# A change to a kernel

A Trainium2 kernel in raw Bass. Each change is traced through the code before it is run; then its result is given, and at the end why.

## The inputs

From the reference program:

~~~python
D_MODEL = 1024
BATCH = 1
SEQ = 1024
DEPTH = 2
DEC_BATCH = 8
DEC_SEQ = 1
PAST_LEN = 2048
PAGE_SIZE = 128
N_MIXERS = 2
HEAD_DIM = 64
RWKV_HEADS = D_MODEL // HEAD_DIM
DECAY_LORA = 64
AAA_LORA = 64
GATE_LORA = 128
N_MIX_VEC = 6
ATT_HEADS = D_MODEL // HEAD_DIM
KV_HEADS = 4
GROUP = ATT_HEADS // KV_HEADS
WINDOW = 128
ATT_BLOCK = 128
ROPE_DIM = HEAD_DIM // 4
ROPE_THETA = 500000.0
D_FF = 4 * D_MODEL
N_RWKV = (DEPTH + N_MIXERS - 1) // N_MIXERS
N_ATTN = DEPTH // N_MIXERS
NORM_EPS = 1e-6
LNX_EPS = 64e-5
N_ADA = 6
kernel_name = 'rwkv7_swa_sink_hybrid_decode_step'
~~~

The reference program's inputs, by name, type and shape:

~~~text
x_prompt: float32 [1, 1024, 1024]
x_sample: float32 [8, 1, 1024]
c_prompt: float32 [1, 1024]
c_sample: float32 [8, 1024]
state_wkv: float32 [1, 8, 16, 64, 64]
state_shift: float32 [1, 8, 1024]
cache_k: float32 [1, 8, 128, 4, 64]
cache_v: float32 [1, 8, 128, 4, 64]
norm1_g: float32 [2, 1024]
norm2_g: float32 [2, 1024]
ada_w: float32 [2, 1024, 6144]
ada_b: float32 [2, 6144]
mlp_up: float32 [2, 1024, 4096]
mlp_down: float32 [2, 4096, 1024]
final_g: float32 [1024]
rw_mix: float32 [1, 6, 1024]
rw_wr: float32 [1, 1024, 1024]
rw_wk: float32 [1, 1024, 1024]
rw_wv: float32 [1, 1024, 1024]
rw_wo: float32 [1, 1024, 1024]
rw_w0: float32 [1, 1024]
rw_w1: float32 [1, 1024, 64]
rw_w2: float32 [1, 64, 1024]
rw_a0: float32 [1, 1024]
rw_a1: float32 [1, 1024, 64]
rw_a2: float32 [1, 64, 1024]
rw_g1: float32 [1, 1024, 128]
rw_g2: float32 [1, 128, 1024]
rw_kk: float32 [1, 1024]
rw_ka: float32 [1, 1024]
rw_rk: float32 [1, 16, 64]
rw_lnx_g: float32 [1, 1024]
rw_lnx_b: float32 [1, 1024]
at_wqkv: float32 [1, 1024, 1536]
at_bqkv: float32 [1, 1536]
at_wo: float32 [1, 1024, 1024]
at_sink: float32 [1, 16]
~~~

## The kernel

This version passes the check below. Parts that the changes do not touch are left out, as marked.

~~~python
from contextlib import ExitStack, contextmanager
import numpy as np
import concourse.bass as bass
from concourse import mybir
F32 = mybir.dt.float32
F32R = mybir.dt.float32r
ALU = mybir.AluOpType
ACT = mybir.ActivationFunctionType
AX = mybir.AxisListType.X
D = 1024
DB = D // 128
SEQ = 1024
DEC = 8
NV = 1 + DEC
TOK = SEQ + DEC
NT = 3
TT = TOK // NT
# ... lines 18 to 21 left out
N_ADA = 6
# ... lines 23 to 34 left out
PARAM_AT = {}
# ... lines 36 to 38 left out
        PARAM_AT[_name] = _at
# ... lines 40 to 47 left out
def shape_constants():
# ... lines 49 to 67 left out
    inv = (np.float32(500000.0) ** (-np.arange(8, dtype=np.float32) / np.float32(8))).astype(np.float32)
# ... lines 69 to 76 left out
class Chain:
    def __init__(self, eng, sem, per=0, i=0, base=0):
        self.eng, self.sem, self.n = eng, sem, 0
        self.start = i * per + base
        self.per = per
# ... lines 82 to 85 left out
class Net:
    def semaphore(self, name):
        self.sems.append(self.nc.alloc_semaphore(name=name))
        return self.sems[-1]
@contextmanager
def stage(net):
    net.sems = []
# ... lines 93 to 95 left out
def tiles(ap, n=TT):
    return ap.rearrange("p (n t) -> p n t", t=n)
def blk(ap, i):
    return ap[:, bass.ds(i, 1), :].rearrange("p a n -> p (a n)")
def build(nc, io):
    with ExitStack() as root:
        net = Net()
        net.nc, net.io = nc, io
        def sb(name, shape, dt=F32):
            return root.enter_context(nc.sbuf_tensor(name, shape, dt))
# ... lines 106 to 111 stand in the diff
        net.scratch = scratch
        net.x_saved = scratch("x_saved", [128, DB, TOK])
        net.hx_saved = scratch("hx_saved", [128, DB, 1 + TOK])
        net.sL, net.sLm, net.sA, net.sG, net.sRt, net.sAt, net.sBt, net.sKt, net.sBS, net.sBV = (
            scratch("scr_" + n, [DB, 128, TOK]) for n in ("L", "Lm", "A", "G", "Rt", "At", "Bt", "Kt", "BS", "BV"))
        net.sM = scratch("scr_M", [NCH, DB, 128, C])
        net.sT = scratch("scr_T", [NCH, DB, 128, C])
        net.sV = scratch("scr_V", [TOK, D])
        net.sY = scratch("scr_Y", [TOK, D])
        net.sSmp = scratch("scr_Smp", [6, DEC, D])
# ... lines 122 to 149 left out
        net.X = sb("X", [128, DB, TOK])
# ... lines 151 to 179 left out
def operands(net, ctx, tag, with_weights=True):
    nc = net.nc
    net.HH = ctx.enter_context(nc.sbuf_tensor(f"{tag}_HH", [128, DB, TOK], F32R))
    net.HL = ctx.enter_context(nc.sbuf_tensor(f"{tag}_HL", [128, DB, TOK], F32R))
    if with_weights:
        weights(net, ctx, tag)
def weights(net, ctx, tag):
    nc = net.nc
    net.wraw = ctx.enter_context(nc.sbuf_tensor(f"{tag}_wraw", [128, 2, DB, 128], F32))
    net.wH = ctx.enter_context(nc.sbuf_tensor(f"{tag}_wH", [128, 2, DB, 128], F32R))
    net.wL = ctx.enter_context(nc.sbuf_tensor(f"{tag}_wL", [128, 2, DB, 128], F32R))
# ... lines 191 to 202 stand in the diff
        def sem(name):
            return net.semaphore(name)
# ... lines 205 to 224 stand in the diff
        block = ctx.enter_context(nc.Block())
        turns = [("param", None)] + [("c", i) for i in range(2)] + [("x", (t, h)) for t in range(DB) for h in range(2)] + [("xs", h) for h in range(2)]
        @block.sync
        def _(sp):
            sp.dma_start(net.const[:], io["const_small"]).then_inc(s_const, 16)
            sp.dma_start(crow[0:1, :], io["c_prompt"]).then_inc(s_c, 16)
            sp.dma_start(crow[1:NV, :], io["c_sample"]).then_inc(s_c, 16)
            sp.wait_ge(s_rows0, 1)
            for t, table in enumerate(PARAM_TABLES):
                for name, n in table:
                    at = PARAM_AT[name] - 128 * t
# ... lines 236 to 246 stand in the diff
                pool.dma_start(xrow[:, t, :], io["x_prompt"][0, t * 128:(t + 1) * 128, :]).then_inc(s_x, 16)
            pool.dma_start(xsrow[:], io["x_sample"].rearrange("b o d -> (b o) d")).then_inc(s_x, 16)
        @block.scalar
# ... lines 250 to 258 stand in the diff
                if n >= 2:
                    pe.wait_ge(s_tp_free, n - 1)
                if what == "param":
# ... lines 262 to 268 left out
                elif what == "x":
                    t, h = arg
                    pe.wait_ge(s_x, 16 * (DB + 1))
                    for q in range(4):
                        ins = pe.transpose(bank[:, q, :], xrow[:, t, (4 * h + q) * 128:(4 * h + q + 1) * 128], ident)
                else:
                    for q in range(4):
# ... lines 276 to 297 stand in the diff
            dve.tensor_tensor(crow[:], crow[:], csig[:], ALU.mult).then_inc(s_sil, 1)
            dve.wait_ge(s_sil0, 1)
            for n, (what, arg) in enumerate(turns):
                bank = tp[n % 2]
                dve.wait_ge(s_tp, n + 1)
                if what == "param":
                    dve.tensor_copy(net.param[:].rearrange("p (t n) -> p t n", t=3), bank[:, 0:3, :]).then_inc(s_tp_free, 1)
# ... lines 305 to 311 left out
                    dve.tensor_copy(net.X[:, 4 * h:4 * h + 4, t * 128:(t + 1) * 128], bank[:]).then_inc(s_tp_free, 1)
# ... lines 313 to 337 stand in the diff
class Norm:
    def __init__(self, net, ctx, tag, gain, shift, keep=None, split=True, sq=None, rs=None, ps=None):
        nc = net.nc
        self.net, self.gain, self.shift, self.keep, self.split = net, gain, shift, keep, split
        sem = lambda name: net.semaphore(f"{tag}_{name}")
        self.sq = ctx.enter_context(nc.sbuf_tensor(f"{tag}_sq", [128, 2, TOK], F32)) if sq is None else sq
        self.rs = ctx.enter_context(nc.sbuf_tensor(f"{tag}_rs", [128, TOK], F32)) if rs is None else rs
        self.ps = ctx.enter_context(nc.psum_tensor(f"{tag}_ps", [128, NT, 512], F32)) if ps is None else ps
        self.s_sq, self.s_used, self.s_sum = sem("sq"), sem("sq_used"), sem("sum")
        self.s_mean, self.s_root, self.s_rs = sem("mean"), sem("root"), sem("rs")
        self.s_xn, self.s_h, self.s_hi, self.s_lo = sem("xn"), sem("h"), sem("hi"), sem("lo")
        self.s_smp, self.s_dv = sem("smp"), sem("dv")
    def pe(self, pe):
        ones = c_(self.net, "ones")
        for b in range(DB):
            pe.wait_ge(self.s_sq, b + 1)
# ... lines 354 to 357 left out
        net = self.net
# ... lines 359 to 376 left out
        net = self.net
# ... lines 378 to 401 left out
        net = self.net
# ... lines 403 to 405 left out
class Panels:
    LOW0, DONE0 = 2, 2 * NT
    def __init__(self, net, ctx, tag, cols=128):
        nc = net.nc
        self.net, self.cols = net, cols
        sem = lambda name: net.semaphore(f"{tag}_{name}")
        self.acc = ctx.enter_context(nc.psum_tensor(f"{tag}_acc", [128, NT, 512], F32))
        self.landed = [sem("landed0"), sem("landed1")]
        self.high, self.low = sem("high"), sem("low")
        self.done, self.free = sem("acc_done"), sem("acc_free")
    def load(self, sp, p, s, src):
        sp.wait_ge(self.low, p + 1)
        sp.dma_start(self.net.wraw[:, s, :, 0:self.cols], src).then_inc(self.landed[s], 16)
    def split(self, pool, p, s, i):
        net = self.net
# ... lines 421 to 427 left out
    def multiply(self, pe, p, s, hi, lo, ready=None, free=None):
        net = self.net
# ... lines 430 to 443 left out
    def summed(self, eng, p, n):
        eng.wait_ge(self.done, p * NT + n + 1 + self.DONE0)
def panel_of(w, m):
    return w[:, bass.ds(m, 128)].rearrange("(k p) m -> p k m", p=128)
# ... lines 448 to 452 left out
        ins = dve.scalar_tensor_tensor(out=X[:, a:z], in0=pan.acc[:, n, 0:z - a], scalar=blk(gate, m)[:, 0:1], in1=X[:, a:z], op0=ALU.mult, op1=ALU.add)
# ... lines 454 to 459 left out
    nc, io = net.nc, net.io
# ... lines 461 to 464 left out
        def sb(name, shape, dt=F32):
            return ctx.enter_context(nc.sbuf_tensor(f"mlp{layer}_{name}", shape, dt))
        def sem(name):
            return net.semaphore(f"mlp{layer}_{name}")
# ... lines 469 to 472 left out
        pan = Panels(net, ctx, f"mlp{layer}p")
        s_relu, s_sqr, s_gh, s_gl, s_smp = sem("relu"), sem("sqr"), sem("gh"), sem("gl"), sem("smp")
        s_added = sem("added")
        block = ctx.enter_context(nc.Block())
# ... lines 477 to 535 left out
def row(scratch, b):
    return scratch[bass.ds(b, 1)].rearrange("a p t -> p (a t)")
def stage_norm1_rwkv(net):
    nc, io = net.nc, net.io
    with ExitStack() as ctx:
        norm = Norm(net, ctx, "rn", net.gain[:, 0], mod_part(net, 0, 0), keep=net.hx[:, :, 1:1 + TOK], split=False)
        sem = lambda name: net.semaphore(f"rn_{name}")
        srow = ctx.enter_context(nc.sbuf_tensor("shift_rows", [DEC, D], F32))
        last = ctx.enter_context(nc.sbuf_tensor("last_rows", [NV, D], F32))
        tp = [ctx.enter_context(nc.psum_tensor(f"rn_tp{i}", [128, 4, 128], F32)) for i in range(2)]
        s_in, s_tp, s_prev, s_last, s_out, s_zero = sem("in"), sem("tp"), sem("prev"), sem("last"), sem("out"), sem("zero")
        ident = c_(net, "ident")
        block = ctx.enter_context(nc.Block())
# ... lines 549 to 586 left out
    def __init__(self, net, ctx, tag, which, s_hx=None):
        self.net, self.at, self.s_hx = net, PARAM_AT["rw_mix"] + 8 * which, s_hx
        sem = lambda name: net.semaphore(f"{tag}_{name}")
        self.buf = ctx.enter_context(net.nc.sbuf_tensor(f"{tag}_xm", [128, 2, TOK], F32))
        self.s_d, self.s_xm, self.s_hi, self.s_lo = sem("d"), sem("xm"), sem("hi"), sem("lo")
    def act(self, act):
        for b in range(DB):
            act.wait_ge(self.s_xm, b + 1)
            act.activation(self.net.HH[:, b, :], self.buf[:, b % 2, :], ACT.Copy).then_inc(self.s_hi, 1)
    def dve(self, dve):
        net = self.net
# ... lines 598 to 613 left out
def stage_lora(net, which):
    nc, io = net.nc, net.io
    tag = f"lora_{which}"
    R = {"w": 64, "a": 64, "g": 128}[which]
    first, second = io[f"rw_{which}1"][0], io[f"rw_{which}2"][0]
# ... lines 619 to 621 left out
        def sb(name, shape, dt=F32):
            return ctx.enter_context(nc.sbuf_tensor(f"{tag}_{name}", shape, dt))
        def sem(name):
            return net.semaphore(f"{tag}_{name}")
        mix = Mix(net, ctx, tag, {"w": 1, "a": 4, "g": 5}[which])
        pan = Panels(net, ctx, tag, R)
# ... lines 628 to 632 left out
        ps = ctx.enter_context(nc.psum_tensor(f"{tag}_ps", [128, NT, 512], F32))
        s_w2, s_in, s_ps, s_ps_free = sem("w2"), sem("inner"), sem("ps"), sem("ps_free")
        s_out, s_dv, s_ready = sem("sig"), sem("dv"), sem("ready")
        s_stored = [sem("stored0"), sem("stored1")]
        block = ctx.enter_context(nc.Block())
# ... lines 638 to 701 left out
def stage_r(net):
    nc, io = net.nc, net.io
    with ExitStack() as ctx:
        def sb(name, shape, dt=F32):
            return ctx.enter_context(nc.sbuf_tensor(f"r_{name}", shape, dt))
        def sem(name):
            return net.semaphore(f"r_{name}")
        mix = Mix(net, ctx, "r", 0)
        pan = Panels(net, ctx, "rp")
        L, Rt = sb("L", [128, 2, TOK]), sb("Rt", [128, 2, TOK])
        s_L, s_P, s_Rt, s_st = [sem("L0"), sem("L1")], sem("P"), sem("Rt"), [sem("st0"), sem("st1")]
        block = ctx.enter_context(nc.Block())
# ... lines 714 to 743 left out
        def _(dve):
# ... lines 745 to 751 left out
            with dve.Fori(0, DB // 2) as j:
                for s in range(2):
                    dve.wait_ge(s_P, j * 2 + s + 1)
                    dve.wait_ge(s_st[s], j * 16 + 16)
                    for n in range(NT):
# ... lines 757 to 759 left out
                        ins.then_inc(pan.free, 1)
                    dve.wait_ge(pan.free, (j * 2 + s) * NT + 2 * NT)
                    dve.sem_inc(s_Rt, 1)
def stage_k(net):
    nc, io = net.nc, net.io
    with ExitStack() as ctx:
        def sb(name, shape, dt=F32):
# ... lines 767 to 780 stand in the diff
        s_M, s_Mev, s_Mst = sem("M"), sem("Mev"), sem("Mst")
# ... lines 782 to 788 stand in the diff
        DV = 8
        block = ctx.enter_context(nc.Block())
        def col(name, b):
            at = PARAM_AT[name]
            return net.param[:, bass.ds(b + at, 1)]
        @block.sync
        def _(sp):
            def body(b, s, i):
                pan.load(sp, b, s, panel_of(w, b * 128))
                sp.wait_ge(s_out, b + 1)
                sp.wait_ge(s_M, b + 1)
                sp.wait_ge(s_st[s], i * 48 + 48)
                for buf, src in ((A, net.sA), (L, net.sL), (Lm, net.sLm), (Rt, net.sRt)):
                    sp.dma_start(buf[:, s, :], row(src, b)).then_inc(s_ld[s], 16)
            around(sp, body)
        @block.gpsimd
        def _(pool):
            with pool.Fori(0, DB // 2) as j:
                for s in range(2):
# ... lines 808 to 818 stand in the diff
                pe.wait_ge(s_Mev, b + 1)
# ... lines 820 to 825 left out
            def squares(b):
# ... lines 827 to 881 stand in the diff
                for dst, src in ((net.sAt, Lm[:, s, :]), (net.sBt, A[:, s, :]), (net.sKt, am[:])):
                    act.dma_start(row(dst, b), src).then_inc(s_st[s], 16)
# ... lines 884 to 891 left out
        def _(dve):
            dve.sem_inc(pan.low, pan.LOW0)
# ... lines 894 to 900 stand in the diff
            dve.sem_inc(s_Mst, 16)
# ... lines 902 to 904 left out
            dve.tensor_scalar(omka[:], ka, -1.0, 1.0, ALU.mult, ALU.add).then_inc(s_dv, 1)
            at = CONST_AT["lt"]
            lt = net.const[:, at:at + C].unsqueeze(1).to_broadcast([128, NCH, C])
            def mask_systems(b):
# ... lines 909 to 921 stand in the diff
                ch.link(dve.tensor_scalar(k[:], k[:], col("rw_kk", b), 1024.0, ALU.mult, ALU.mult))
                if not (isinstance(b, int) and b == 0):
# ... lines 924 to 935 stand in the diff
                assert ch.n == DV
            around(dve, body)
            mask_systems(DB - 1)
def around(eng, body):
    body(0, 0, 0)
    with eng.Fori(0, DB // 2 - 1) as i:
        body(i * 2 + 1, 1, i)
        body(i * 2 + 2, 0, i + 1)
    body(DB - 1, 1, DB // 2 - 1)
def stage_v(net):
    nc, io = net.nc, net.io
    with ExitStack() as ctx:
        def sb(name, shape, dt=F32):
            return ctx.enter_context(nc.sbuf_tensor(f"v_{name}", shape, dt))
        def sem(name):
            return net.semaphore(f"v_{name}")
        with ExitStack() as mctx:
            net.hx = mctx.enter_context(nc.sbuf_tensor("hx_again", [128, DB, 1 + TOK], F32))
            s_hx = [sem(f"hx{b}") for b in range(DB)]
            mix = Mix(net, mctx, "v", 3, s_hx)
# ... lines 956 to 962 left out
        pan = Panels(net, ctx, "vp")
        v, bs = sb("v", [128, 2, TOK]), sb("bs", [128, 2, TOK])
        tok, stok = sb("tok", [128, 2, 4, 128]), sb("stok", [DEC, 128])
        Z, tmp = sb("Z", [128, 2, C * C]), sb("tmp", [128, 2, 1024])
# ... lines 967 to 972 stand in the diff
        systems = lambda t: t.rearrange("(g c) b (r s) t -> g (c b r) (s t)", g=2, r=2)
        block = ctx.enter_context(nc.Block())
        @block.sync
# ... lines 976 to 987 stand in the diff
                sp.dma_start(systems(net.sT)[g], Z[:, g, :]).then_inc(s_zst, 16)
            sp.wait_ge(s_zst, 32)
        @block.gpsimd
        def _(pool):
            def product(b, s, i):
                pool.wait_ge(s_v, b * NT + NT)
                pool.wait_ge(s_bs[s], i * 16 + 16)
                pool.tensor_tensor(bs[:, s, :], bs[:, s, :], v[:, s, :], ALU.mult).then_inc(s_bv, 1)
            def body(b, s, i):
                pan.split(pool, b, s, i)
                if not (isinstance(b, int) and b == 0):
                    product(b - 1, 1 - s, i + s - 1)
# ... lines 1000 to 1002 left out
        def _(pe):
            def turn(b, s):
                pe.wait_ge(s_v, b * NT + NT)
                for h in range(2):
                    pe.wait_ge(s_tev, b * 3 + h + 1)
                    for q in range(4):
                        t = (4 * h + q) * 128
                        ins = pe.transpose(tb[h][:, q, :], v[:, s, t:t + 128], ident)
# ... lines 1011 to 1021 stand in the diff
            def out(b):
                act.wait_ge(s_vst, b * 48 + 48)
                for h in range(2):
                    act.wait_ge(s_t, b * 3 + h + 1)
                    act.activation(tok[:, h], tb[h][:], ACT.Copy).then_inc(s_tev, 1)
                act.wait_ge(s_t, b * 3 + 3)
                act.activation(stok[:], tb[2][0:DEC, 0, :], ACT.Copy).then_inc(s_tev, 1)
# ... lines 1029 to 1031 left out
                    act.dma_start(cols[512 * h:512 * h + 512].rearrange("(q p) c -> p q c", p=128), tok[:, h]).then_inc(s_vst, 16)
                act.dma_start(cols[SEQ:TOK], stok[:]).then_inc(s_vst, 16)
# ... lines 1034 to 1040 stand in the diff
                for n in range(NT):
                    t = slice(n * TT, (n + 1) * TT)
                    pan.summed(act, b, n)
# ... lines 1044 to 1057 stand in the diff
            for s in range(2):
                act.wait_ge(s_bvst[s], 16 * (DB // 2) + 16)
        @block.vector
        def _(dve):
            dve.sem_inc(pan.low, pan.LOW0)
            dve.sem_inc(pan.done, pan.DONE0)
# ... lines 1064 to 1069 stand in the diff
            n = 0
            for s in range(1, C - 1):
                for g in range(2):
# ... lines 1073 to 1077 left out
                    dve.tensor_tensor(p, z[:, 0:s, s:s + 1].to_broadcast(shape), z[:, s:s + 1, s + 1:C].to_broadcast(shape), ALU.mult).then_inc(s_z, 1)
                    n += 1
                for g in range(2):
# ... lines 1081 to 1083 left out
                    dve.wait_ge(s_z, n - 1)
# ... lines 1085 to 1090 stand in the diff
        def sb(name, shape, dt=F32):
            return ctx.enter_context(nc.sbuf_tensor(f"step_{name}", shape, dt))
        def sem(name):
            return net.semaphore(f"step_{name}")
# ... lines 1095 to 1097 left out
        S, tmp = sb("S", [128, HD, HD]), sb("tmp", [128, HD, HD])
        sa, y = sb("sa", [128, HD]), sb("y", [128, HD])
        tb = [ctx.enter_context(nc.psum_tensor(f"step_tb{i}", [128, 4, 128], F32)) for i in range(2)]
        s_in, s_S, s_t, s_tev, s_rows, s_vec, s_dv, s_out = sem("in"), sem("S"), sem("t"), sem("tev"), sem("rows"), sem("vec"), sem("dv"), sem("out")
        ident = c_(net, "ident")
        block = ctx.enter_context(nc.Block())
# ... lines 1104 to 1135 left out
        def _(dve):
            ch = Chain(dve, s_dv)
            At, Rt, Bt, Kt, P, V = (vec[:, i, :] for i in range(6))
# ... lines 1139 to 1153 left out
def stage_scan(net):
    nc, io = net.nc, net.io
    Q = DB // 2
    BODY = 4
    with ExitStack() as ctx:
        def sb(name, shape, dt=F32):
            return ctx.enter_context(nc.sbuf_tensor(f"c_{name}", shape, dt))
        def sem(name):
            return net.semaphore(f"c_{name}")
# ... lines 1163 to 1165 left out
        V = sb("V", [128, 2, 2, DB, 128])
        G = sb("G", [128, 2, DB, 5, C])
        S, U, SA = sb("S", [128, DB, 128]), sb("U", [128, DB, 128]), sb("SA", [128, DB, 128])
# ... lines 1169 to 1179 left out
        s_T, s_Tev, s_out = sem("T"), sem("Tev"), sem("out")
        ident = c_(net, "ident")
# ... lines 1182 to 1186 left out
        block = ctx.enter_context(nc.Block())
# ... lines 1188 to 1376 left out
    def __init__(self, net, ctx, tag, w, gate):
        self.net, self.w, self.gate = net, w, gate
        self.pan = Panels(net, ctx, tag)
        self.smp = ctx.enter_context(net.nc.sbuf_tensor(f"{tag}_smp", [128, DEC], F32))
        self.s_smp = net.semaphore(f"{tag}_smp")
# ... lines 1382 to 1385 left out
    def load(self, sp, j, s):
        self.pan.load(sp, j * 2 + s, s, panel_of(self.w, j * 256 + s * 128))
# ... lines 1388 to 1391 left out
    def pe(self, pe, ready=None):
# ... lines 1393 to 1399 left out
    def dve(self, dve):
        with dve.Fori(0, DB // 2) as j:
            for s in range(2):
                m = j * 2 + s
                add_gated(dve, self.net, self.pan, m, m, self.gate, self.smp[:], self.pan.free, self.s_smp, m)
def stage_rwkv_out(net):
    nc, io = net.nc, net.io
    with ExitStack() as ctx:
        def sb(name, shape, dt=F32):
            return ctx.enter_context(nc.sbuf_tensor(f"o_{name}", shape, dt))
        def sem(name):
            return net.semaphore(f"o_{name}")
        proj = Project(net, ctx, "op", io["rw_wo"][0], mod_part(net, 0, 2))
        rows, sq = sb("rows", [128, 2, D]), sb("sq", [128, D])
# ... lines 1414 to 1418 left out
        s_var, s_dv = sem("var"), sem("dv")
        s_bg, s_aff, s_u, s_hi, s_lo = [sem("bg0"), sem("bg1")], sem("aff"), sem("u"), sem("hi"), sem("lo")
        ident = c_(net, "ident")
        TILES = SEQ // 128
        LINKS = 7
        block = ctx.enter_context(nc.Block())
# ... lines 1425 to 1431 left out
            def load(t, s, i, n):
                sp.wait_ge(s_t, t * 2 + 2)
                sp.dma_start(rows[0:n, s, :], net.sY[bass.ds(t * 128, n)]).then_inc(s_y[s], 16)
# ... lines 1435 to 1466 left out
            def body(t, s, i, n):
                act.wait_ge(s_var, t + 1)
                act.activation(var[0:n], var[0:n], ACT.Sqrt).then_inc(s_root, 1)
                for h in range(2):
                    act.wait_ge(s_t, t * 2 + h + 5)
                    act.activation(yc[:, 4 * h:4 * h + 4, bass.ds(t * 128, n)], tb[2 * s + h][:, :, 0:n], ACT.Copy).then_inc(s_tev, 1)
# ... lines 1473 to 1519 left out
    nc, io = net.nc, net.io
    with ExitStack() as ctx:
        def sb(name, shape, dt=F32):
            return ctx.enter_context(nc.sbuf_tensor(f"q_{name}", shape, dt))
        def sem(name):
            return net.semaphore(f"q_{name}")
        weights(net, ctx, "q")
        pan = Panels(net, ctx, "qp")
# ... lines 1528 to 1530 left out
        ps = ctx.enter_context(nc.psum_tensor("q_ps", [128, NT, 512], F32))
        norm = Norm(net, ctx, "qn", net.gain[:, 2], mod_part(net, 1, 0), sq=kv, rs=cos, ps=ps)
        tb = [ctx.enter_context(nc.psum_tensor(f"q_tb{i}", [128, 4, 128], F32)) for i in range(2)]
        s_ang, s_x, s_t, s_tev, s_sw, s_rot, s_dv, s_kd = sem("ang"), sem("x"), sem("t"), sem("tev"), sem("sw"), sem("rot"), sem("dv"), sem("kd")
        s_vd = sem("vd")
        ident, swap = c_(net, "ident"), c_(net, "swap")
# ... lines 1537 to 1540 left out
        block = ctx.enter_context(nc.Block())
# ... lines 1542 to 1560 left out
            def turn(v):
                pe.wait_ge(s_x, v * NT + NT)
                for n in range(3):
                    pe.wait_ge(s_tev, 3 * v + n + 1)
                    for q in range(4 if n < 2 else 1):
                        cols, t = (128, (4 * n + q) * 128) if n < 2 else (DEC, SEQ)
                        ins = pe.transpose(tb[(3 * v + n) % 2][0:cols, q, :], kv[:, v, t:t + cols], ident)
                    ins.then_inc(s_t, 1)
# ... lines 1569 to 1582 left out
            def body(b, s, i):
                pan.multiply(pe, b + 4, s, net.HH, net.HL)
                if isinstance(b, int) and b == 0:
                    partners(3, kv[:, 1, :])
                else:
                    partners(b + 3, blk(net.Q, b - 1))
# ... lines 1589 to 1649 left out
def stage_attend_samples(net):
    nc, io = net.nc, net.io
    with ExitStack() as ctx:
        def sb(name, shape, dt=F32):
            return ctx.enter_context(nc.sbuf_tensor(f"as_{name}", shape, dt))
        def sem(name):
            return net.semaphore(f"as_{name}")
# ... lines 1657 to 1659 left out
        ST, PT = sb("ST", [WIN, 128]), sb("PT", [WIN, 128])
        R = sb("R", [128, WIN + 1])
# ... lines 1662 to 1667 left out
        s_ck, s_cv, s_sink, s_zero, s_out = sem("ck"), sem("cv"), sem("sink"), sem("zero"), sem("out")
        s_t, s_tev, s_q, s_ST, s_STev, s_R, s_dv = sem("t"), sem("tev"), sem("q"), sem("ST"), sem("STev"), sem("R"), sem("dv")
        s_e, s_P, s_PT, s_PTev, s_O, s_k, s_kev = sem("e"), sem("P"), sem("PT"), sem("PTev"), sem("O"), sem("k"), sem("kev")
        s_hi = sem("hi")
        ident, ones = c_(net, "ident"), c_(net, "ones")
        LAST = SEQ // 128 - 1
        block = ctx.enter_context(nc.Block())
# ... lines 1675 to 1699 left out
            def turn(s):
                if s >= 2:
                    pe.wait_ge(s_tev, s - 1)
                for k in range(KV):
                    ins = pe.transpose(tb[s % 2][:, k, :], ck[:, s, k].rearrange("w a d -> w (a d)"), ident)
                ins.then_inc(s_t, 1)
# ... lines 1706 to 1787 left out
def stage_attend(net):
    nc, io = net.nc, net.io
    TILES = SEQ // 128
    with ExitStack() as ctx:
        def sb(name, shape, dt=F32):
            return ctx.enter_context(nc.sbuf_tensor(f"at_{name}", shape, dt))
        def sem(name):
            return net.semaphore(f"at_{name}")
        mask, sink = sb("mask", [128, 256]), sb("sink", [128, HEADS])
        S = sb("S", [128, 2, 4, 256])
# ... lines 1798 to 1805 left out
        s_t, s_tev, s_o, s_hi, s_lo, s_dv, s_dv2 = sem("t"), sem("tev"), sem("o"), sem("hi"), sem("lo"), sem("dv"), sem("dv2")
        ident = c_(net, "ident")
        block = ctx.enter_context(nc.Block())
# ... lines 1809 to 1859 left out
            def turn(t, k):
                n, first = keys(t)
                pe.wait_ge(s_P, t * KV + k + 1)
                pe.wait_ge(s_tev, t * KV + k + 1)
                for g in range(4):
                    for j in range(n):
                        ins = pe.transpose(pT[:, g, j, :], S[:, k % 2, g, j * 128:(j + 1) * 128], ident)
                ins.then_inc(s_t, 1)
# ... lines 1868 to 1965 left out
    nc, io = net.nc, net.io
# ... lines 1967 to 1969 left out
        block = ctx.enter_context(nc.Block())
# ... lines 1971 to 1977 left out
def stage_final(net):
    nc, io = net.nc, net.io
    with ExitStack() as ctx:
        y = ctx.enter_context(nc.sbuf_tensor("f_y", [128, DB, TOK], F32))
        rows = ctx.enter_context(nc.sbuf_tensor("f_rows", [128, 2, D], F32))
# ... lines 1983 to 1985 left out
        s_zero, s_t, s_tev, s_out = net.semaphore("f_zero"), net.semaphore("f_t"), net.semaphore("f_tev"), [net.semaphore("f_out0"), net.semaphore("f_out1")]
        ident = c_(net, "ident")
        TILES = SEQ // 128
        block = ctx.enter_context(nc.Block())
# ... lines 1990 to 2010 left out
            def turn(t, s, i, n):
                for h in range(2):
                    pe.wait_ge(s_tev, t * 2 + h + 1)
                    for q in range(4):
                        ins = pe.transpose(tb[2 * s + h][0:n, q, :], y[:, 4 * h + q, t * 128:t * 128 + n], ident)
                    ins.then_inc(s_t, 1)
# ... lines 2017 to 2022 left out
            def body(t, s, i, n):
                act.wait_ge(s_out[s], i * 16 + 16)
                for h in range(2):
                    act.wait_ge(s_t, t * 2 + h + 1)
                    act.activation(rows[0:n, s, h * 512:(h + 1) * 512].rearrange("p (q c) -> p q c", q=4), tb[2 * s + h][0:n], ACT.Copy).then_inc(s_tev, 1)
# ... lines 2028 to 2040 left out
    arrays, io = {}, {}
# ... lines 2042 to 2044 left out
        io[name] = nc.dram_tensor(f"in_{name}", a.shape, F32, kind="ExternalInput").ap()
# ... lines 2046 to 2052 left out
    arrays, io = layout(nc, inputs)
# ... lines 2054 to 2056 left out
~~~

## The check

Each version is built for the chip and then run in the instruction-level simulator with its race detector on. The run must end, and the outputs must be finite and agree with the reference within bounds. A version can fail by a data race, a semaphore race, a deadlock, NaN or inf, wrong values, a read of memory that it has not written, or a refusal by the build. The simulator fills memory that was never written with NaN and refuses most reads of bytes that still belong to an earlier tile. The race detector takes semaphore waits and drains, with what follows from them, as order. Queue order serves between TensorE's matmuls and transposes, except in the row-tile case below; on another engine it does not order a compute instruction's write after an earlier compute instruction's read, whatever the distance. It also counts as data races, when nothing orders them, two engines on one PSUM bank and 32-partition quadrant, reads included; two matmuls from different row tiles of one tiling mode into one bank and quadrant; and two Pool instructions in which different Q7 cores both read or both write the same 16 partitions, the cores being counted from each operand's start partition. A wait on an engine's compute instruction covers its earlier compute instructions. Most reads of SBUF or PSUM bytes last written under another tensor's name are refused, padding included.

## Change 1, to the kernel above

~~~diff
--- before.py
+++ after.py
@@ -106,6 +106,7 @@
         net.const = sb("const", [128, CONST_N])
         net.param = sb("param", [128, 3 * 128])
         net.mod = sb("mod", [128, 2 * N_ADA * DB, NV])
+        net.csil = sb("c_silu", [128, DB, 32])
         net.gain = sb("gain", [128, 5, DB, NV])
         def scratch(name, shape):
             return nc.dram_tensor(name, shape, F32).ap()
@@ -191,12 +192,61 @@
 def c_(net, name):
     at = CONST_AT[name]
     return net.const[:, at:at + dict(CONST_COLS)[name]]
+class Ada:
+    GROUP = 2048
+    PER_LAYER = N_ADA * D // GROUP
+    SLOTS = 4
+    def __init__(self, net, ctx, tag):
+        nc = net.nc
+        self.net = net
+        sem = lambda name: net.semaphore(f"{tag}_{name}")
+        self.ring = ctx.enter_context(nc.sbuf_tensor(f"{tag}_ring", [128, self.SLOTS, self.GROUP], F32))
+        self.strip = ctx.enter_context(nc.sbuf_tensor(f"{tag}_strip", [128, 512], F32))
+        self.acc = ctx.enter_context(nc.psum_tensor(f"{tag}_acc", [128, 512], F32))
+        self.accT = ctx.enter_context(nc.psum_tensor(f"{tag}_accT", [128, 4, 128], F32))
+        self.s_w = [sem(f"w{k}") for k in range(self.SLOTS)]
+        self.s_used, self.s_acc, self.s_strip, self.s_accT, self.s_mod = sem("used"), sem("acc"), sem("strip"), sem("accT"), sem("mod")
+    def load(self, sp, g, layer, column):
+        for k in range(DB):
+            sp.wait_ge(self.s_used, g * DB + k + 1)
+            w = self.net.io["ada_w"][bass.ds(layer, 1), k * 128:(k + 1) * 128, bass.ds(column, self.GROUP)]
+            sp.dma_start(self.ring[:, k % self.SLOTS, :], w.rearrange("a p n -> p (a n)")).then_inc(self.s_w[k % self.SLOTS], 16)
+    def multiply(self, pe, g):
+        pe.wait_ge(self.s_strip, g + 1)
+        for k in range(DB):
+            s = k % self.SLOTS
+            pe.wait_ge(self.s_w[s], g * 16 * (DB // self.SLOTS) + 16 * (k // self.SLOTS + 1))
+            for q in range(4):
+                ins = pe.matmul(self.acc[32 * q:32 * q + 32, :], self.net.csil[:, k, :], self.ring[:, s, 512 * q:512 * q + 512], start=(k == 0), stop=(k == DB - 1), tile_position=(0, 32 * q))
+            ins.then_inc(self.s_used, 1)
+        pe.wait_ge(self.s_used, (g + 1) * DB + self.SLOTS)
+        pe.sem_inc(self.s_acc, 1)
+    def turn(self, pe, g):
+        pe.wait_ge(self.s_strip, g + 2)
+        pe.wait_ge(self.s_mod, g + 1)
+        for r in range(4):
+            ins = pe.transpose(self.accT[:, r, :], self.strip[:, r * 128:(r + 1) * 128], c_(self.net, "ident"))
+        ins.then_inc(self.s_accT, 1)
+    def strips_out(self, act, g):
+        act.wait_ge(self.s_acc, g + 1)
+        act.activation(self.strip[:], self.acc[:], ACT.Copy).then_inc(self.s_strip, 1)
+    def turned_out(self, act, g, block):
+        act.wait_ge(self.s_accT, g + 1)
+        for q in range(4):
+            ins = act.activation(self.net.mod[:, bass.ds(block + 4 * q, 4), :], self.accT[:, :, 32 * q:32 * q + NV], ACT.Copy)
+        ins.then_inc(self.s_mod, 1)
+def add_ada_bias(dve, net, first, n, done):
+    at = PARAM_AT["ada_b"] + first
+    m = net.mod[:, first:first + n, :]
+    dve.tensor_tensor(m, m, net.param[:, at:at + n].unsqueeze(2).to_broadcast([128, n, NV]), ALU.add).then_inc(done, 1)
+def make_gain(dve, net, slot, done):
+    layer = slot // 2
+    scale = mod_part(net, layer, (1, 4)[slot % 2])
+    at = PARAM_AT[("norm1_g", "norm2_g")[slot % 2]] + DB * layer
+    g = net.param[:, at:at + DB].unsqueeze(2).to_broadcast([128, DB, NV])
+    dve.scalar_tensor_tensor(out=net.gain[:, slot], in0=scale, scalar=1.0, in1=g, op0=ALU.add, op1=ALU.mult).then_inc(done, 1)
 def stage_start(net):
     nc, io = net.nc, net.io
-    GROUP = 2048
-    groups = 2 * N_ADA * D // GROUP
-    per_layer = groups // 2
-    SLOTS = 6
     with ExitStack() as ctx:
         def sb(name, shape, dt=F32):
             return ctx.enter_context(nc.sbuf_tensor(name, shape, dt))
@@ -205,20 +255,15 @@
         rows = sb("param_rows", [128, 3, 128])
         crow = sb("c_row", [NV, D])
         csig = sb("c_sig", [NV, D])
-        csil = sb("c_silu", [128, DB, 32])
+        csil = net.csil
         xrow = sb("x_rows", [128, DB, D])
         xsrow = sb("xs_rows", [DEC, D])
-        ada_w = sb("ada_ring", [128, 8, GROUP])
-        strip = sb("ada_strip", [128, 512])
+        ada = Ada(net, ctx, "ada0")
         tp = [ctx.enter_context(nc.psum_tensor(f"tp{i}", [128, 4, 128], F32)) for i in range(2)]
-        acc = ctx.enter_context(nc.psum_tensor("ada_acc", [128, 512], F32))
-        accT = ctx.enter_context(nc.psum_tensor("ada_accT", [128, 4, 128], F32))
         s_const, s_param, s_c, s_x = sem("s_const"), sem("s_param"), sem("s_c"), sem("s_x")
-        s_w = [sem(f"s_adaw{k}") for k in range(8)]
         s_rows0 = sem("s_rows_zero")
         s_sig, s_sil, s_sil0, s_silT = sem("s_sig"), sem("s_sil"), sem("s_sil_zero"), sem("s_silT")
         s_tp, s_tp_free = sem("s_tp"), sem("s_tp_free")
-        s_acc, s_strip, s_accT, s_mod = sem("s_acc"), sem("s_strip"), sem("s_accT"), sem("s_mod")
         s_dv = sem("s_dv")
         ident = c_(net, "ident")
         n_param = 0
@@ -236,11 +281,7 @@
                     ap = io[name]
                     ap = ap.rearrange({1: "(r p) -> r p", 2: "a (r p) -> (a r) p", 3: "a b (r p) -> (a b r) p"}[len(ap.shape)], p=128) if name != "rw_rk" else ap.rearrange("a (b h) d -> (a b) (h d)", h=2)
                     sp.dma_start(rows[at:at + n, t, :], ap).then_inc(s_param, 16)
-            for l in range(2):
-                with sp.Fori(0, per_layer) as g:
-                    for k in range(8):
-                        sp.wait_ge(s_acc, g + l * per_layer + 1)
-                        sp.dma_start(ada_w[:, k, :], io["ada_w"][l, k * 128:(k + 1) * 128, bass.ds(g * GROUP, GROUP)]).then_inc(s_w[k], 16)
+            ada.load(sp, 0, 0, 0)
         @block.gpsimd
         def _(pool):
             for t in range(DB):
@@ -250,9 +291,11 @@
         def _(act):
             act.wait_ge(s_c, 32)
             nc.scalar.activation(csig[:], crow[:], ACT.Sigmoid).then_inc(s_sig, 1)
+            ada.strips_out(act, 0)
+            ada.turned_out(act, 0, 0)
         @block.tensor
         def _(pe):
-            pe.sem_inc(s_acc, 1)
+            pe.sem_inc(ada.s_used, ada.SLOTS)
             pe.wait_ge(s_const, 16)
             for n, (what, arg) in enumerate(turns):
                 bank = tp[n % 2]
@@ -276,22 +319,12 @@
                         ins = pe.transpose(bank[:, q, 0:DEC], xsrow[:, (4 * arg + q) * 128:(4 * arg + q + 1) * 128], ident[0:DEC, 0:DEC])
                 ins.then_inc(s_tp, 1)
             pe.wait_ge(s_silT, 2)
-            with pe.Fori(0, groups) as g:
-                pe.wait_ge(s_strip, g + 1)
-                for k in range(8):
-                    pe.wait_ge(s_w[k], g * 16 + 16)
-                    for q in range(4):
-                        ins = pe.matmul(acc[32 * q:32 * q + 32, :], csil[:, k, :], ada_w[:, k, 512 * q:512 * q + 512], start=(k == 0), stop=(k == 7), tile_position=(0, 32 * q))
-                ins.then_inc(s_acc, 1)
-                pe.wait_ge(s_strip, g + 2)
-                pe.wait_ge(s_mod, g + 1)
-                for r in range(4):
-                    ins = pe.transpose(accT[:, r, :], strip[:, r * 128:(r + 1) * 128], ident)
-                ins.then_inc(s_accT, 1)
+            ada.multiply(pe, 0)
+            ada.turn(pe, 0)
         @block.vector
         def _(dve):
-            dve.sem_inc(s_strip, 1)
-            dve.sem_inc(s_mod, 1)
+            dve.sem_inc(ada.s_strip, 1)
+            dve.sem_inc(ada.s_mod, 1)
             dve.memset(rows[:], 0.0).then_inc(s_rows0, 1)
             dve.memset(csil[:], 0.0).then_inc(s_sil0, 1)
             dve.wait_ge(s_sig, 1)
@@ -313,25 +346,13 @@
                 else:
                     dve.tensor_copy(net.X[:, 4 * arg:4 * arg + 4, SEQ:TOK], bank[:, :, 0:DEC]).then_inc(s_tp_free, 1)
             dve.wait_ge(s_tp_free, len(turns))
-            adab = net.param[:, PARAM_AT["ada_b"]:PARAM_AT["ada_b"] + 96]
-            with dve.Fori(0, groups) as g:
-                dve.wait_ge(s_acc, g + 2)
-                dve.tensor_copy(strip[:], acc[:]).then_inc(s_strip, 1)
-                dve.wait_ge(s_accT, g + 1)
-                dve.tensor_tensor(
-                    net.mod[:, bass.ds(g * 16, 16), :].rearrange("p (q r) v -> p q r v", r=4),
-                    accT[:].rearrange("p r (q v) -> p q r v", v=32)[:, :, :, 0:NV],
-                    adab[:, bass.ds(g * 16, 16)].rearrange("p (q r) -> p q r", r=4).unsqueeze(3).to_broadcast([128, 4, 4, NV]),
-                    ALU.add).then_inc(s_mod, 1)
-            dve.wait_ge(s_mod, groups + 1)
-            for n, (name, l, part) in enumerate([("norm1_g", 0, 1), ("norm2_g", 0, 4), ("norm1_g", 1, 1), ("norm2_g", 1, 4)]):
-                at = PARAM_AT[name] + 8 * l
-                scale = net.mod[:, (l * N_ADA + part) * DB:(l * N_ADA + part + 1) * DB, :]
-                g = net.param[:, at:at + DB].unsqueeze(2).to_broadcast([128, DB, NV])
-                dve.scalar_tensor_tensor(out=net.gain[:, n], in0=scale, scalar=1.0, in1=g, op0=ALU.add, op1=ALU.mult).then_inc(s_dv, 1)
+            dve.wait_ge(ada.s_mod, 2)
+            add_ada_bias(dve, net, 0, 2 * DB, s_dv)
+            dve.wait_ge(s_dv, 1)
+            make_gain(dve, net, 0, s_dv)
             at = PARAM_AT["final_g"]
             dve.tensor_copy(net.gain[:, 4], net.param[:, at:at + DB].unsqueeze(2).to_broadcast([128, DB, NV])).then_inc(s_dv, 1)
-            dve.wait_ge(s_dv, 5)
+            dve.wait_ge(s_dv, 3)
 def mod_part(net, layer, part):
     at = (layer * N_ADA + part) * DB
     return net.mod[:, at:at + DB, :]
@@ -767,14 +788,10 @@
             return ctx.enter_context(nc.sbuf_tensor(f"k_{name}", shape, dt))
         def sem(name):
             return net.semaphore(f"k_{name}")
-        with ExitStack() as mctx:
-            mix = Mix(net, mctx, "k", 2)
-            block = mctx.enter_context(nc.Block())
-            block.scalar(mix.act)
-            block.vector(mix.dve)
+        mix = Mix(net, ctx, "k", 2)
         pan = Panels(net, ctx, "kp")
         A, L, Lm, Rt = (sb(n, [128, 2, TOK]) for n in ("a", "L", "Lm", "Rt"))
-        k, inv, am, bs = (sb(n, [128, TOK]) for n in ("k", "inv", "am", "bs"))
+        k, sq, inv, am, bq, bs = (sb(n, [128, TOK]) for n in ("k", "sq", "inv", "am", "bq", "bs"))
         omka = sb("omka", [128, DB])
         M = sb("M", [128, NCH, C])
         pM = ctx.enter_context(nc.psum_tensor("k_pM", [128, NCH, C], F32))
@@ -782,7 +799,7 @@
         ps = ctx.enter_context(nc.psum_tensor("k_ps", [128, NT, 512], F32))
         s_ld, s_st, s_bst = [sem("ld0"), sem("ld1")], [sem("st0"), sem("st1")], sem("bst")
         s_sq, s_exp, s_ln, s_inv, s_bsev = sem("sq"), sem("exp"), sem("ln"), sem("inv"), sem("bsev")
-        s_m, s_out, s_bq, s_dv, s_ssr = sem("max"), sem("out"), sem("bonus"), sem("dv"), sem("ss_read")
+        s_m, s_out, s_bq, s_dv = sem("max"), sem("out"), sem("bonus"), sem("dv")
         s_ss, s_bsum = sem("ss"), sem("bsum")
         w = io["rw_wk"][0]
         headsum = c_(net, "headsum")
@@ -808,11 +825,11 @@
                     pan.split(pool, j * 2 + s, s, j)
         @block.tensor
         def _(pe):
-            def bonus(b):
+            def bonus(b, m):
                 pe.wait_ge(s_bq, b + 1)
-                pe.wait_ge(s_ssr, b + 1)
+                pe.wait_ge(s_m, m)
                 for n in range(NT):
-                    ins = pe.matmul(ps[:, n, 0:TT], headsum, inv[:, n * TT:(n + 1) * TT], start=True, stop=True)
+                    ins = pe.matmul(ps[:, n, 0:TT], headsum, bq[:, n * TT:(n + 1) * TT], start=True, stop=True)
                 ins.then_inc(s_bsum, 1)
             def systems_ready(b):
                 pe.wait_ge(s_out, b + 3)
@@ -827,55 +844,57 @@
                 pe.wait_ge(s_bsev, b + 1)
                 for n in range(NT):
                     pe.wait_ge(s_sq, b * NT + n + 1)
-                    ins = pe.matmul(ps[:, n, 0:TT], headsum, inv[:, n * TT:(n + 1) * TT], start=True, stop=True)
+                    ins = pe.matmul(ps[:, n, 0:TT], headsum, sq[:, n * TT:(n + 1) * TT], start=True, stop=True)
                 ins.then_inc(s_ss, 1)
             def body(b, s, i):
-                pan.multiply(pe, b, s, net.HH, net.HL)
-                if not (isinstance(b, int) and b == 0):
-                    bonus(b - 1)
+                first = isinstance(b, int) and b == 0
+                pan.multiply(pe, b, s, net.HH, net.HL, ready=(mix.s_lo, 1))
+                if not first:
                     systems_ready(b - 1)
                 squares(b)
-                if not (isinstance(b, int) and b == 0):
+                if not first:
                     systems(b - 1, 1 - s)
+                    bonus(b - 1, b + 2)
             around(pe, body)
             systems_ready(DB - 1)
-            bonus(DB - 1)
+            pe.wait_ge(s_bsev, DB + 1)
+            bonus(DB - 1, DB + 1)
             systems(DB - 1, 1)
         @block.scalar
         def _(act):
+            mix.act(act)
             def bonus_out(b):
-                act.wait_ge(s_bsum, b + 1)
+                act.wait_ge(s_bsum, b + 2)
                 act.wait_ge(s_bst, b * 16 + 16)
                 act.activation(tiles(bs[:]), ps[:, :, 0:TT], ACT.Copy).then_inc(s_bsev, 1)
-                act.wait_ge(s_bsev, b + 2)
+                act.wait_ge(s_bsev, b + 3)
                 act.dma_start(row(net.sBS, b), bs[:]).then_inc(s_bst, 16)
             def save_systems(b):
                 act.wait_ge(s_Mev, b + 2)
                 act.dma_start(net.sM[:, bass.ds(b, 1)].rearrange("c a p t -> p c (a t)"), M[:]).then_inc(s_Mst, 16)
             def body(b, s, i):
                 first = isinstance(b, int) and b == 0
+                act.wait_ge(s_m, b + 1)
+                pan.summed(act, b, NT - 1)
                 for n in range(NT):
                     t = slice(n * TT, (n + 1) * TT)
-                    pan.summed(act, b, n)
-                    if n == 0:
-                        act.wait_ge(s_out, b + 2)
-                    act.activation(k[:, t], pan.acc[:, n, 0:TT], ACT.Copy).then_inc(pan.free, 1)
-                if not first:
-                    bonus_out(b - 1)
-                act.wait_ge(pan.free, b * NT + 2 * NT)
+                    act.activation(sq[:, t], pan.acc[:, n, 0:TT], ACT.Square, scale=col("rw_kk", b)).then_inc(s_sq, 1)
+                act.wait_ge(s_out, b + 2)
                 for n in range(NT):
                     t = slice(n * TT, (n + 1) * TT)
-                    act.activation(inv[:, t], k[:, t], ACT.Square, scale=col("rw_kk", b)).then_inc(s_sq, 1)
+                    act.activation(k[:, t], pan.acc[:, n, 0:TT], ACT.Copy).then_inc(pan.free, 1)
+                act.wait_ge(s_m, b + 2)
+                act.activation(inv[:], sq[:], ACT.Ln).then_inc(s_ln, 1)
+                act.wait_ge(s_ln, b + 1)
+                act.activation(inv[:], inv[:], ACT.Exp, scale=-0.5).then_inc(s_inv, 1)
                 act.wait_ge(s_ld[s], i * 64 + 64)
                 act.activation(blk(net.pend, b), L[:, s, C - 1:SEQ:C], ACT.Exp).then_inc(s_exp, 1)
                 act.activation(blk(net.Ps, b), L[:, s, SEQ:TOK], ACT.Exp).then_inc(s_exp, 1)
                 act.wait_ge(s_exp, b * 4 + 2)
                 act.activation(L[:, s, :], L[:, s, :], ACT.Exp, scale=-1.0).then_inc(s_exp, 1)
                 act.activation(Lm[:, s, :], Lm[:, s, :], ACT.Exp).then_inc(s_exp, 1)
-                act.wait_ge(s_m, b + 1)
-                act.activation(inv[:], inv[:], ACT.Ln).then_inc(s_ln, 1)
-                act.wait_ge(s_ln, b + 1)
-                act.activation(inv[:], inv[:], ACT.Exp, scale=-0.5).then_inc(s_inv, 1)
+                if not first:
+                    bonus_out(b - 1)
                 act.wait_ge(s_out, b + 3)
                 if not first:
                     save_systems(b - 1)
@@ -894,7 +913,10 @@
             dve.sem_inc(pan.done, pan.DONE0)
             dve.sem_inc(pan.free, NT)
             dve.sem_inc(s_out, 2)
-            dve.sem_inc(s_bsev, 1)
+            dve.sem_inc(s_bsev, 2)
+            dve.sem_inc(s_m, 1)
+            dve.sem_inc(s_bsum, 1)
+            mix.dve(dve)
             dve.sem_inc(s_bst, 16)
             dve.sem_inc(s_M, 2)
             dve.sem_inc(s_Mev, 1)
@@ -909,13 +931,14 @@
                 dve.wait_ge(s_M, b + 3)
                 dve.wait_ge(s_Mst, b * 16 + 16)
                 dve.tensor_tensor(M[:], pM[:], lt, ALU.mult).then_inc(s_Mev, 1)
+            dve.wait_ge(s_dv, 1)
             def body(b, s, i):
                 ch = Chain(dve, s_dv, DV, b, 1)
                 a, e2, e1 = A[:, s, :], L[:, s, :], Lm[:, s, :]
                 dve.wait_ge(s_ss, b + 1)
-                dve.tensor_scalar(tiles(inv[:]), ps[:, :, 0:TT], 1e-24, float(2 ** 20), ALU.max, ALU.mult).then_inc(s_m, 1)
-                dve.wait_ge(s_m, b + 1)
+                dve.tensor_scalar(tiles(sq[:]), ps[:, :, 0:TT], 1e-24, float(2 ** 20), ALU.max, ALU.mult).then_inc(s_m, 1)
                 dve.wait_ge(s_ld[s], i * 64 + 64)
+                dve.wait_ge(pan.free, b * NT + 2 * NT)
                 dve.wait_ge(s_st[1 - s], (i + s) * 48 + 48)
                 ch.link(dve.tensor_scalar(am[:], a, col("rw_ka", b), omka[:, bass.ds(b, 1)], ALU.mult, ALU.add))
                 ch.link(dve.tensor_tensor(am[:], am[:], k[:], ALU.mult))
@@ -924,12 +947,12 @@
                     mask_systems(b - 1)
                 dve.wait_ge(s_inv, b + 1)
                 ch.link(dve.tensor_tensor(k[:], k[:], inv[:], ALU.mult))
-                dve.sem_inc(s_ssr, 1)
                 dve.wait_ge(s_exp, b * 4 + 4)
                 ch.link(dve.tensor_tensor(a, a, k[:], ALU.mult))
                 ch.link(dve.tensor_tensor(am[:], am[:], e2, ALU.mult))
                 ch.link(dve.tensor_tensor(a, a, e2, ALU.mult))
-                dve.scalar_tensor_tensor(out=inv[:], in0=Rt[:, s, :], scalar=col("rw_rk", b), in1=am[:], op0=ALU.mult, op1=ALU.mult).then_inc(s_bq, 1)
+                dve.wait_ge(s_bsum, b + 1)
+                dve.scalar_tensor_tensor(out=bq[:], in0=Rt[:, s, :], scalar=col("rw_rk", b), in1=am[:], op0=ALU.mult, op1=ALU.mult).then_inc(s_bq, 1)
                 ch.link(dve.scalar_tensor_tensor(out=e1, in0=k[:], scalar=-1.0, in1=e1, op0=ALU.mult, op1=ALU.mult))
                 dve.wait_ge(s_bq, b + 1)
                 dve.sem_inc(s_out, 1)
@@ -967,6 +990,11 @@
         tb = [ctx.enter_context(nc.psum_tensor(f"v_tb{i}", [128, 4, 128], F32)) for i in range(3)]
         s_bs, s_v, s_bv, s_bvst = [sem("bs0"), sem("bs1")], sem("v"), sem("bv"), [sem("bvst0"), sem("bvst1")]
         s_t, s_tev, s_vst, s_M, s_z, s_diag, s_zst = sem("t"), sem("tev"), sem("vst"), sem("M"), sem("z"), sem("diag"), sem("zst")
+        ada = Ada(net, ctx, "ada1")
+        s_mod = sem("mod")
+        A0 = 2
+        G0 = 1
+        NG = 2 * Ada.PER_LAYER - G0
         ident = c_(net, "ident")
         w = io["rw_wv"][0]
         half = NCH // 2
@@ -976,12 +1004,21 @@
         def _(sp):
             for g in range(2):
                 sp.dma_start(Z[:, g, :], systems(net.sM)[g]).then_inc(s_M, 16)
-            with sp.Fori(0, DB // 2) as j:
+            def body(b, s, i, ada_from=None):
+                sp.wait_ge(s_bvst[s], i * 16 + 16)
+                sp.dma_start(bs[:, s, :], row(net.sBS, b)).then_inc(s_bs[s], 16)
+                if not (isinstance(b, int) and b == DB - 1):
+                    pan.load(sp, b + 1, 1 - s, panel_of(w, b * 128 + 128))
+                if ada_from:
+                    ada.load(sp, b - A0, *ada_from)
+            pan.load(sp, 0, 0, panel_of(w, 0))
+            for b in range(A0):
+                body(b, b, 0)
+            with sp.Fori(1, DB // 2 - 1) as i:
                 for s in range(2):
-                    b = j * 2 + s
-                    pan.load(sp, b, s, panel_of(w, b * 128))
-                    sp.wait_ge(s_bvst[s], j * 16 + 16)
-                    sp.dma_start(bs[:, s, :], row(net.sBS, b)).then_inc(s_bs[s], 16)
+                    body(i * 2 + s, s, i, (i - 1, (1 + s) * Ada.GROUP))
+            body(DB - 2, 0, DB // 2 - 1, (1, 0))
+            body(DB - 1, 1, DB // 2 - 1)
             for g in range(2):
                 sp.wait_ge(s_z, 4 * (C - 2) - 1 + g)
                 sp.wait_ge(s_diag, 1)
@@ -1011,11 +1048,22 @@
                     ins.then_inc(s_t, 1)
                 pe.wait_ge(s_tev, b * 3 + 3)
                 pe.transpose(tb[2][0:DEC, 0, :], v[:, s, SEQ:TOK], ident).then_inc(s_t, 1)
-            def body(b, s, i):
+            def body(b, s, with_ada=False):
                 pan.multiply(pe, b, s, net.HH, net.HL)
+                if with_ada:
+                    ada.multiply(pe, b - A0)
                 if not (isinstance(b, int) and b == 0):
                     turn(b - 1, 1 - s)
-            around(pe, body)
+                if with_ada:
+                    ada.turn(pe, b - A0)
+            pe.sem_inc(ada.s_used, ada.SLOTS)
+            for b in range(A0):
+                body(b, b)
+            with pe.Fori(1, DB // 2 - 1) as i:
+                for s in range(2):
+                    body(i * 2 + s, s, True)
+            body(DB - 2, 0, True)
+            body(DB - 1, 1)
             turn(DB - 1, 1)
         @block.scalar
         def _(act):
@@ -1034,7 +1082,7 @@
             def product_out(b, s):
                 act.wait_ge(s_bv, b + 1)
                 act.dma_start(row(net.sBV, b), bs[:, s, :]).then_inc(s_bvst[s], 16)
-            def body(b, s, i):
+            def body(b, s, i, ada_to=None):
                 if not (isinstance(b, int) and b < 2):
                     act.wait_ge(s_bv, b - 1)
                     act.wait_ge(s_t, b * 3 - 3)
@@ -1044,14 +1092,20 @@
                     act.activation(v[:, s, t], pan.acc[:, n, 0:TT], ACT.Copy).then_inc(s_v, 1)
                 act.wait_ge(s_v, b * NT + NT)
                 act.sem_inc(pan.free, NT)
+                if ada_to is not None:
+                    ada.strips_out(act, b - A0)
                 if not (isinstance(b, int) and b == 0):
                     out(b - 1)
                     product_out(b - 1, 1 - s)
-            body(0, 0, 0)
-            body(1, 1, 0)
-            with act.Fori(1, DB // 2) as i:
-                body(i * 2, 0, i)
-                body(i * 2 + 1, 1, i)
+                if ada_to is not None:
+                    ada.turned_out(act, b - A0, ada_to)
+            for b in range(A0):
+                body(b, b, 0)
+            with act.Fori(1, DB // 2 - 1) as i:
+                for s in range(2):
+                    body(i * 2 + s, s, i, (i - 1) * N_ADA * DB + (1 + s) * 2 * DB)
+            body(DB - 2, 0, DB // 2 - 1, N_ADA * DB)
+            body(DB - 1, 1, DB // 2 - 1)
             out(DB - 1)
             product_out(DB - 1, 1)
             act.wait_ge(s_vst, DB * 48 + 48)
@@ -1064,6 +1118,8 @@
             dve.sem_inc(pan.free, NT)
             dve.sem_inc(s_tev, 3)
             dve.sem_inc(s_vst, 48)
+            dve.sem_inc(ada.s_strip, 1)
+            dve.sem_inc(ada.s_mod, 1)
             for s in range(2):
                 dve.sem_inc(s_bvst[s], 16)
             dve.wait_ge(s_M, 32)
@@ -1085,6 +1141,12 @@
                     dve.tensor_tensor(z[:, 0:s, s + 1:C], z[:, 0:s, s + 1:C], p, ALU.add).then_inc(s_z, 1)
                     n += 1
             dve.memset(Z[:, :, 0:C * C:C + 1], 1.0).then_inc(s_diag, 1)
+            dve.wait_ge(ada.s_mod, NG + 1)
+            add_ada_bias(dve, net, G0 * 2 * DB, NG * 2 * DB, s_mod)
+            dve.wait_ge(s_mod, 1)
+            for slot in range(1, 4):
+                make_gain(dve, net, slot, s_mod)
+            dve.wait_ge(s_mod, 4)
 def stage_samples(net):
     nc, io = net.nc, net.io
     with ExitStack() as ctx:
~~~

### Trace

1. The diff, hunk by hunk.
- Root gains `net.csil` [128, 8, 32], 1024 bytes per partition.
- Class `Ada` is new: ring of 4 slots × 2048, strip, two one-bank PSUM tensors, semaphores `s_w[0..3]`, `s_used`, `s_acc`, `s_strip`, `s_accT`, `s_mod`. Helpers `add_ada_bias` and `make_gain` are new.
- `stage_start` runs only group 0. Its bias and gain cover blocks 0..15, slot 0 and slot 4.
- `stage_k`: Mix moves into the main block, `sq` and `bq` split off `inv`, `s_ssr` goes, the starting values of `s_bsev`, `s_m` and `s_bsum` change, and bonus moves after systems.
- `stage_v`: the SP, PE and ACT loops are restructured around five Ada groups. DVE ends with bias and gains 1..3.

2. Ada ring. `load` waits `s_used >= g*DB+k+1`, and the start value is 4. For g=0, k=0..3 the values 1..4 hold at once. k=4 needs 5, so the k=0 matmuls are done and slot 0 is free. For g=4, k=7 the wait is 40: 4 plus 36 uses, and use 35 (counted from 0) was that slot's last reader. `s_w[s]` wants `g*32+16*(k//4+1)`: 16, 32, 48, and so on, one load each. A second load on a slot is issued only after the first was consumed, so no two DMAs in flight share a count.

3. Ada accumulators. `multiply(g)` waits `s_strip >= g+1`; DVE gives 1 and each `strips_out` one more, so `acc` has been read. After the matmuls PE waits `s_used >= (g+1)*8+4`, exactly the count reached, then does `sem_inc(s_acc,1)`. The increment is therefore not a mere dispatch signal. `strips_out(g)` overwrites strip: was `turn(g-1)` finished reading? ACT has already passed `s_accT >= g` in `turned_out(g-1)`. `turn(g)` waits `s_mod >= g+1`, so `accT` was read. Both banks are guarded.

4. Operands and layout. The four matmuls use column tiles 0, 32, 64, 96 of one row tile, so one bank is allowed, and each `start` clears only its own quadrant as the Trainium skill's PSUM page describes. `acc[32q+v, j]` is column 512q+j; transposed it is `accT[c, r, 32q+v]`, block 4q+r. `turned_out` writes `block+4q .. +4` from `accT[:, :, 32q:32q+NV]`, shape [128,4,9]. All 128 strip rows are written because csil has 32 columns, zeroed by the memset before use.

5. `stage_start`. The DVE wait `s_mod >= 2` is 1+1. Bias goes to blocks 0..15 (`s_dv` 1), is waited for, then gain 0 reads blocks 8..15 (2), then slot 4 (3); the final wait is 3. The printed norm stage reads `net.gain[:, 0]` and part (0,0), both ready.

6. `stage_v` groups. Fori(1, 3): b=2 loads (0, 2048) to block 16; b=3 (0, 4096) to 32; b=4 (1, 2048) to 64; b=5 (1, 4096) to 80; b=6 (1, 0) to 48. Local g runs 0..4. All of 16..95 are covered, and the DVE wait is `NG+1` = 6. Bias takes 16..95 and `s_mod` becomes 1; gain slots 1, 2, 3 read (0,4), (1,1), (1,4) with the old parameter offsets. The final wait is 4.

7. `stage_v` deadlock? SP: load(0); body 0: bs 0, load 1; body 1: bs 1, load 2; body 2: `s_bvst[0] >= 32`, met by product_out(0) in ACT body 1, then load 3, then Ada load 0. Its k=4 needs PE in body 2, whose panel 2 was loaded before. SP body 3 wants `s_bvst[1] >= 32`: ACT body 2 does strips_out(0), out(1), product_out(1), needing PE multiply(0) and turn(1), both ahead of `ada.turn`. `ada.turn(0)` needs strips_out(0), which precedes out(1) on ACT. turned_out(0) comes last and follows `ada.turn(0)`. For b=6, i=3, `s_bvst[0] >= 64` is 16 plus products 0, 2, 4. Body 7 skips the load. No cycle.

8. `stage_v` PSUM: panels 3, tb 3, acc 1, accT 1, together 8 banks, the full memory. The Mix stage sits in `mctx` and Mix has no PSUM.

9. Space in `stage_v`: NCH=16 and C=64 follow from the systems pattern. HH and HL 66048, weights 24576, v and bs 16512, tok and stok 4608, Z 32768, tmp 8192, Ada 34816: 187520 plus small root tensors. X would add 33024, but `x_saved` and the late line `net.X = sb(...)` suggest that it is not resident; those lines are left out. In `stage_k`: 66048+24576+33024 (A, L, Lm, Rt)+24768+4096+8256 (mix)+33056 (hx) = 193824, plus about 10 KB of root, against about 212,800. X could not have fitted beside the earlier version either. The total cannot be closed exactly.

10. `stage_k`, `sq`. ACT body b waits `s_m >= b+1` (start value 1), so max(b-1) is finished, and with it PE's reads of `sq` via `s_ss`. Its own Ln read of b-1 is covered by `s_ln >= b`. Square reads `pan.acc` after the last bank's sum; PE waits `b*NT+n+1`. DVE max rewrites `sq` after `s_ss`, and Ln waits `s_m >= b+2`.

11. `ps` ownership. Order in PE body b: squares(b), systems(b-1), bonus(b-1). squares(b) waits `s_bsev >= b+1` with start value 2, so outs 0..b-2 are done. Is squares(1) free to overwrite before max(0) reads, since bsev 2 holds from the start? It also waits `s_sq >= 4`, and ACT issues that Square only after `s_m >= 2`, which is max(0). That closes it. bonus(b-1) waits `s_m >= b+2`, so max(b) has read. squares(b+1) needs bsev b+2, i.e. bonus_out(b-1). At the end, 9 equals 2+7 outs, then `s_m >= 9` equals 1+8.

12. `bq`, `k`, `inv`. `bq` is written after `s_bsum >= b+1`: 1 plus bonuses 0..b-1. ACT's bonus_out(b-1) waits the same b+1, and its `s_bsev` wait is b+2 = 2+b. The `k` copies wait `s_out >= b+2`, so DVE body b-1 is over; DVE reads `k` after `pan.free >= 3b+6`, all three copies. `inv` is rewritten after that same `s_out`, hence after DVE's multiply. The Square reads of `pan.acc` precede the Copies whose increments free the banks.

13. `stage_k` deadlock? DVE body b needs systems(b-1) in its mask, then `s_inv`, then bonus(b-1). PE reaches systems(b-1) and bonus(b-1) after squares(b), needing ACT's Squares and bonus_out(b-2), DVE's body b-1 and, for bonus(b-1), max(b). ACT's bonus_out waits on bonus(b-1), which needs max(b), already issued by DVE before its own waits. SP's load for b+1 wants `s_M >= b+2`, met by systems(b-1).

14. Mix in the block: mix.act and mix.dve come first in their queues, and start increments issued after mix.dve only delay first waits. PE takes `ready=(mix.s_lo, 1)`; the body of `multiply` is left out, but its argument exists for this use. HH is covered through DVE's wait on `s_hi`, as far as the printed part shows. `omka` is covered by `dve.wait_ge(s_dv, 1)`.

15. Weighing. No fault was found. The riskiest new access is squares(1) writing `ps` beside max(0), closed by `act.wait_ge(s_m, b + 1)` ahead of Square. The remaining doubts are the SBUF total and the unseen `ready` handling. The forecast is a pass.

Verdict before the run: it passes the check (chance of passing: 82 in 100).

### Result

The version passed the check.

## Why change 1 passed

A near version failed with a data race:

~~~text
RaceCondition: Single-core race (core 0)
WRITE(k_bq) without proper synchronization with prior op READ(k_bq) which is PE instruction #1206, but this WRITE is only synchronized with PE instructions through #1205.
Prior Instruction I-2463 :  PE Matmult wait:S[k_max]>=R[PE_tmp_2416] out=[dt.float32@k_ps_set:[[1536, 128], [1, 344]]] in=[dt.float32@k_bq_set:[[1032, 128], [1, 344]], dt.float32@const_set+256:[[704, 128], [1, 128]]] start_tensor_calc=True stop_tensor_calc=True tile_size=(128, 128) tile_position=(0, 0) 
[cut]
~~~

From that version to this one:

~~~diff
--- before.py
+++ after.py
@@ -858,4 +858,5 @@
             around(pe, body)
             systems_ready(DB - 1)
+            pe.wait_ge(s_bsev, DB + 1)
             bonus(DB - 1, DB + 1)
             systems(DB - 1, 1)
@@ -864,5 +865,5 @@
             mix.act(act)
             def bonus_out(b):
-                act.wait_ge(s_bsum, b + 1)
+                act.wait_ge(s_bsum, b + 2)
                 act.wait_ge(s_bst, b * 16 + 16)
                 act.activation(tiles(bs[:]), ps[:, :, 0:TT], ACT.Copy).then_inc(s_bsev, 1)
@@ -915,4 +916,5 @@
             dve.sem_inc(s_bsev, 2)
             dve.sem_inc(s_m, 1)
+            dve.sem_inc(s_bsum, 1)
             mix.dve(dve)
             dve.sem_inc(s_bst, 16)
@@ -950,4 +952,5 @@
                 ch.link(dve.tensor_tensor(am[:], am[:], e2, ALU.mult))
                 ch.link(dve.tensor_tensor(a, a, e2, ALU.mult))
+                dve.wait_ge(s_bsum, b + 1)
                 dve.scalar_tensor_tensor(out=bq[:], in0=Rt[:, s, :], scalar=col("rw_rk", b), in1=am[:], op0=ALU.mult, op1=ALU.mult).then_inc(s_bq, 1)
                 ch.link(dve.scalar_tensor_tensor(out=e1, in0=k[:], scalar=-1.0, in1=e1, op0=ALU.mult, op1=ALU.mult))
~~~

The easiest place to break is the reuse of `bq`. It is one buffer: DVE body b rewrites it, while PE runs `bonus(b-1)`, which reads it, after `squares(b)` and `systems(b-1)`. The line that keeps it right is `dve.wait_ge(s_bsum, b + 1)`. `s_bsum` starts at 1 and each bonus adds 1 on its last matmul, so b+1 means bonuses 0..b-1 have read `bq`. `bonus_out(b-1)` then waits b+1 through its `b + 2`.

The near version lacked that wait, the starting increment and the shift in `bonus_out`. It also lacked `pe.wait_ge(s_bsev, DB + 1)`, which guards another buffer: it holds the last bonus's write of `ps` until `bonus_out(DB - 2)` has read it, and the message does not concern it. Its message names a WRITE of `k_bq` against the PE matmul #1206, which waits on `k_max`, reads `k_bq` and writes `k_ps`: the first matmul of a bonus. DVE was ordered only through #1205. That is likely the last matmul of `systems(b-1)`, reached by the mask's `dve.wait_ge(s_M, b + 3)`; a wait covers earlier PE instructions, not the bonus behind it. The deciding rule, that a write must be ordered after another engine's read by a semaphore, comes from the check's text and the message; the Trainium skill's architecture page also says that engines run in parallel and synchronise only through semaphores.

On a chip. No chip run of this version is shown, and a pass in the simulator leaves that open.

The trace in hindsight. The forecast was right. Step 12 decided it: it gives `s_bsum` as 1 plus bonuses 0..b-1 and ties it to the `bq` write, the very access that raced in the near version. Steps 10 and 11 close `sq` and `ps` with counts that recount correctly. Step 15 ranks `squares(1)` against `max(0)` as the riskiest access, whereas the near run shows `bq` to be the exposed one. Step 9 rested on left-out lines for whether X is resident, and step 14 guessed at Mix's wait on `s_hi` and at how `multiply` uses `ready`. The pass settles the build's space and those orderings for the simulator only.

To carry over. When a buffer is split off and its PE reader moved behind another PE job, check that the next DVE write waits on an increment that covers that reader, such as its own or a later PE compute instruction's. A wait on the job in front does not cover it.
